# Two-layer transformer trunk with gating, convolution, feed-forward, attention and routed experts

A Trainium2 kernel in raw Bass, and a series of changes to it. Each change is traced through the code, then its result is given.

The kernel gives each engine its own program in one `nc.Block()` and orders them with named semaphores. The sync engine streams weight granules into raw slots, ACT copies each half into `w_hi` as F32R, DVE stores the remainder in `w_lo`, and PE multiplies with `split_matmul`, which sums hi·hi, lo·hi and hi·lo; `hi_done`, `lo_done` and `used` count halves through a ring of six slots. Activations are split the same way into `xT_hi` and `xT_lo` after PE has transposed them into PSUM. Working tensors share the SBUF buffer `SC` in areas of 1024 columns and the eight banks of `PS`, and a wait has to stand between the last reader of an area or bank and its next writer. In the first layer DVE normalises `vc`, PE applies `wsT` to it as a gate, DVE runs a three-tap convolution and forms `ya` and `ybT`, and both results feed the output projection.

## The inputs

The reference program's inputs, by name, type and shape:

~~~text
x: float32 [1, 256, 1024]
p: float32 [2, 1, 256, 256]
norm_g: float32 [2, 4, 1024]
w_in_ab: float32 [1, 1024, 2560]
a_ln_g: float32 [1, 512]
a_ln_b: float32 [1, 512]
a_ws: float32 [1, 8, 128, 128]
a_bs: float32 [1, 8, 128]
b_conv: float32 [1, 3, 512]
w_out_ab: float32 [1, 1024, 1024]
ffn_w_gu: float32 [1, 1024, 5632]
ffn_w_down: float32 [1, 2816, 1024]
w_in_c: float32 [1, 1024, 4096]
lb_param: float32 [2, 1024]
c_onorm_g: float32 [1, 1024]
w_out_c: float32 [1, 1024, 1024]
w_router: float32 [1, 1024, 8]
b_router: float32 [1, 8]
e_w_gu: float32 [1, 8, 1024, 7168]
e_w_down: float32 [1, 8, 3584, 1024]
ple_w_proj: float32 [2, 256, 1024]
ple_w_gate: float32 [2, 1024, 1024]
~~~

## The kernel

This version passes the check below. Parts that the changes do not touch are left out, as marked.

~~~python
from contextlib import ExitStack
import concourse.bass as bass
from concourse import mybir
ALU = mybir.AluOpType
ACT = mybir.ActivationFunctionType
AXX = mybir.AxisListType.X
F32 = mybir.dt.float32
F32R = mybir.dt.float32r
BF16 = mybir.dt.bfloat16
I32 = mybir.dt.int32
U8 = mybir.dt.uint8
P = 128
RING = 6
RAW = 3
GW = 2048
HW = GW // 2
N = 512
EPS = 1e-6
V_N00, V_N02, V_N10, V_N12, V_LB0, V_LB1, V_ABS, V_CONV, V_COLS = 0, 8, 16, 24, 32, 40, 48, 56, 68
def trunk(nc, x_d, pT_d, columns_d, norm_g, w_in_ab, a_ln_g, a_ln_b, wsT_d, w_out_ab, ffn_w_gu,
          ffn_w_down, w_in_c, c_onorm_g, w_out_c, w_router, b_router, e_w_gu, e_w_down,
          ple_w_proj, ple_w_gate, out_d):
    _, SEQ, D = x_d.shape
    T = SEQ // P
    KT = D // P
    HK = KT // 2
    FF = ffn_w_down.shape[1]
    FB = FF // 256
    E = e_w_down.shape[1]
    EF = e_w_down.shape[2]
    EU = EF // N
    ITEM = 6 * EU
    XTRA = T * P * 2 // (P + 1)
    ITEMS = E + XTRA
    HEADS, HD = 8, 128
    AH, AD = wsT_d.shape[1], a_ln_g.shape[1] // wsT_d.shape[1]
    AW = AH * AD
    G_AB = 0
    G_OUT = G_AB + 2 * 5
    G_FFN = G_OUT + 4
    G_PLE0 = G_FFN + 3 * FB
    G_INC = G_PLE0 + 5
    G_OUTC = G_INC + 16
    G_MOE = G_OUTC + 4
    assert G_MOE % RING == 0 and ITEM % RING == 0 and G_MOE % RAW == 0
    with ExitStack() as ctx:
        def sb(name, shape, dt=F32):
            return ctx.enter_context(nc.sbuf_tensor(name, shape, dt))
        def sem(name):
            return ctx.enter_context(nc.semaphore(name))
# ... lines 51 to 54 left out
        xn = sb("xn", [P, T, D])
        xT_hi = sb("xT_hi", [P, KT, SEQ], F32R)
        xT_lo = sb("xT_lo", [P, KT, SEQ], F32R)
        gain = sb("gain", [P, D])
        hT_hi = sb("hT_hi", [P, N], F32R)
        hT_lo = sb("hT_lo", [P, N], F32R)
        SC = sb("SC", [P, 9 * 1024 + 8])
        ident = sb("ident", [P, P])
        ones = sb("ones", [P, P])
        before = sb("before", [P, P])
        iota_c = sb("iota_c", [P, P])
        seg = sb("seg", [P, 7, P], U8)
        zeros = sb("zeros", [P, N], BF16)
        junk = sb("junk", [P, T * D], BF16)
        vcol = sb("vcol", [P, V_COLS])
        wr_hi = sb("wr_hi", [P, KT, E], F32R)
        wr_lo = sb("wr_lo", [P, KT, E], F32R)
        br = sb("br", [P, E])
        ss = sb("ss", [P, 8])
        nr = sb("nr", [P, 3, 16])
        lbc = sb("lbc", [P, 4, HEADS])
        rt = sb("rt", [P, 384])
        tab = sb("tab", [P, 2, T, ITEMS + 2])
        selT = sb("selT", [P, T, P], F32R)
        cur = sb("cur", [P, 2, T])
        itab = sb("itab", [1, 8], I32)
        PS = ctx.enter_context(nc.psum_tensor("PS", [P, 8, N], F32))
        def area(k, n=1):
            return SC[:, 1024 * k:1024 * (k + n)]
        wr = SC[:, 1024:1024 + KT * E].rearrange("p (k e) -> p k e", k=KT)
        av = area(0).rearrange("p (t n) -> p t n", t=T)
        xb = area(1).rearrange("p (t n) -> p t n", t=T)
        bg = area(2).rearrange("p (t n) -> p t n", t=T)
        wsT = area(4).rearrange("p (h i) -> p h i", h=AH)
        lng = SC[:, 5 * 1024:5 * 1024 + AW]
        lnb = SC[:, 5 * 1024 + AW:6 * 1024]
        vc = area(6).rearrange("p (t n) -> p t n", t=T)
        sq = area(7).rearrange("p (t n) -> p t n", t=T)
        cT = SC[:, 8 * 1024:8 * 1024 + HK * (SEQ + 2)].rearrange("p (k s) -> p k s", k=HK)
        conv = area(6).rearrange("p (k s) -> p k s", k=HK)
        ybT = area(7).rearrange("p (k s) -> p k s", k=HK)
        uu = xn[:, 0, :].rearrange("p (t n) -> p t n", t=T)
        ya = xn[:, 1, :].rearrange("p (t n) -> p t n", t=T)
        yg = (area(5).rearrange("p (c n) -> p c n", c=2), area(8).rearrange("p (c n) -> p c n", c=2))
        sg = junk[:, :].bitcast(F32)[:, 0:N]
        hh = junk[:, :].bitcast(F32)[:, N:2 * N]
        pT_in = SC[:, 4 * 1024 + 512:5 * 1024]
        pgate = area(6, 2).rearrange("p (t c n) -> p t c n", t=T, c=2)
        qT = area(0, 2).rearrange("p (h s) -> p h s", h=HEADS)
        kT = area(2, 2).rearrange("p (h s) -> p h s", h=HEADS)
        attn = area(4, 2).rearrange("p (h t n) -> p h t n", h=HEADS, t=T)
        attx = area(6).rearrange("p (h n) -> p h n", h=HEADS)
        iv = area(7, 2).rearrange("p (t n) -> p t n", t=T)
        f_nat = area(4, 2).rearrange("p (t n) -> p t n", t=T)
        q_nat = area(7, 2).rearrange("p (t n) -> p t n", t=T)
        fT = xn[:, :, :].rearrange("p t n -> p (t n)").rearrange("p (h s) -> p h s", h=HEADS)
        tot = area(6)
        oo = area(0, 2).rearrange("p (t n) -> p t n", t=T)
        osq = area(2, 2)
        gg = xn
        acc = area(0, 2).rearrange("p (t n) -> p t n", t=T)
        ye_hi, ye_lo = xT_hi[:, :, P:2 * P], xT_lo[:, :, P:2 * P]
        sel = SC[:, 4 * 1024:4 * 1024 + T * P].rearrange("p (t c) -> p t c", t=T)
        x_full = [sem(f"x_full{t}") for t in range(T)]
        raw_full = [(sem(f"raw_full{i}a"), sem(f"raw_full{i}b")) for i in range(RING)]
        hi_done, lo_done, used = sem("hi_done"), sem("lo_done"), sem("used")
        gain_full, gain_free = sem("gain_full"), sem("gain_free")
# ... lines 122 to 129 left out
        x_ready = sem("x_ready")
        v_gelu, vn_ready, xb_ready, c_ready, bg_ready, u_ready = (
            sem("v_gelu"), sem("vn_ready"), sem("xb_ready"), sem("c_ready"), sem("bg_ready"), sem("u_ready"))
        cT_psum, cT_ready, bgT_psum, yb_ready, gm_done, ya_ready = (
            sem("cT_psum"), sem("cT_ready"), sem("bgT_psum"), sem("yb_ready"), sem("gm_done"), sem("ya_ready"))
        yT_psum, ybT_ready, yb_act, ya_act, yaT_ready = sem("yT_psum"), sem("ybT_ready"), sem("yb_act"), sem("ya_act"), sem("yaT_ready")
        y_tile0 = sem("y_tile0")
        silu_done, h_ready, cur_step = sem("silu_done"), sem("h_ready"), sem("cur_step")
# ... lines 138 to 153 left out
        stored = sem("stored")
        more_raw = [area(k, 2) for k in (2, 5, 7)]
        def raw_slot(g):
            return g % RAW if g < G_MOE else g % RING
        def raw_part(g, s):
            k = raw_slot(g)
            return raw[:, k, s * HW:(s + 1) * HW] if k < RAW else more_raw[k - RAW][:, s * HW:(s + 1) * HW]
        def raw_count(g, turns):
            if g < G_MOE:
                return turns * (16 * RING // RAW) + 16 * (g // RAW + 1)
            return turns * 16 + 16 * ((g - G_MOE) // RING + 1 + (G_MOE // RAW if g % RING < RAW else 0))
        block = ctx.enter_context(nc.Block())
        @block.sync
        def _(sp):
            def load(g, src, turns=0, first=False):
                back = RAW if g < G_MOE or first else RING
                for s in range(2):
                    part = slice(s * HW, (s + 1) * HW)
                    if g >= RAW:
                        sp.wait_ge(lo_done, turns * 2 * RING + (2 * (g - back) + s + 1))
                    sp.dma_start(raw_part(g, s), src[:, part]).then_inc(raw_full[raw_slot(g)][s], 16)
            for t in range(T):
                sp.dma_start(x[:, t, :], x_d[0, t * P:(t + 1) * P, :]).then_inc(x_full[t], 16)
# ... lines 177 to 186 left out
            def load_gu(g, b, turns=0):
                for h in range(2):
                    load(g + h, ffn_w_gu[bass.ds(2 * b + h, 1), :, :].rearrange("g p n -> p (g n)"), turns)
            def load_down(g, b, turns=0):
                load(g, ffn_w_down[0][bass.ds(b * 256, 256), :].rearrange("(p r) n -> p (r n)", p=P), turns)
# ... lines 192 to 197 left out
            def load_ple(layer, g, turns=0):
                load(g, ple_w_proj[layer].rearrange("(p r) n -> p (r n)", p=P), turns)
                for j in range(4):
                    load(g + 1 + j, ple_w_gate[4 * layer + j], turns)
# ... lines 202 to 211 left out
            dn = e_w_down[0].rearrange("e f n -> e (f n)")
            def unit_gu(g, e, u, turns, first=False):
                for q in range(4):
                    if first and q == RAW:
                        sp.wait_ge(o_ready, T)
                    src = e_w_gu[bass.ds(e, 1), bass.ds(u * 4 + q, 1), :, :]
                    load(g + q, src.rearrange("e g p n -> p (e g n)"), turns, first and q < RAW)
            def unit_down(g, e, u, turns):
                for j in range(2):
                    src = dn[bass.ds(e, 1), bass.ds(u * (N * D) + j * 256 * D, 256 * D)]
                    load(g + j, src.rearrange("e (p m) -> p (e m)", p=P), turns)
# ... lines 223 to 252 left out
            def step(ins):
                count[0] += 1
                ins.then_inc(pool_step, 1)
                pool.wait_ge(pool_step, count[0])
# ... lines 257 to 285 left out
        def _(pe):
            def split_matmul(out, a_hi, a_lo, b_hi, b_lo, start, stop):
                pe.matmul(out, a_hi, b_hi, start=start, stop=False, skip_group_check=True)
                pe.matmul(out, a_lo, b_hi, start=False, stop=False, skip_group_check=True)
                return pe.matmul(out, a_hi, b_lo, start=False, stop=stop, skip_group_check=True)
            banks_of = ((0, 1), (2, 3), (4, 5), (6, 7), (4, 6), (5, 7))
            OUT = 4
            def part(g, s, t, pair, h, first, last):
                for j in (2 * s, 2 * s + 1):
                    r = slice(j * N, (j + 1) * N)
                    tok = slice(t * P, (t + 1) * P)
                    m = split_matmul(PS[:, banks_of[pair][t], :], xT_hi[:, HK * h + j, tok], xT_lo[:, HK * h + j, tok],
                                     w_hi[:, g % RING, r], w_lo[:, g % RING, r],
                                     first and j == 0, last and j == HK - 1)
                return m
            def half_granule(g, pair, h, first, last, turns=0):
                for s in range(2):
                    pe.wait_ge(lo_done, turns * 2 * RING + (2 * g + s + 1))
                    for t in range(T):
                        m = part(g, s, t, pair, h, first, last)
                    m.then_inc(used, 1)
            def tile_by_tile(granules, ready, turn=(), closing=False, turns=0):
                for t in range(T):
                    if ready is not None:
                        pe.wait_ge(xT_ready, ready + t + 1)
                    for g, pair, h, first, last in granules:
                        if g == granules[-1][0] and t < len(turn):
                            turn[t]()
                        for s in range(2):
                            if t == 0:
                                pe.wait_ge(lo_done, turns * 2 * RING + (2 * g + s + 1))
                            m = part(g, s, t, pair, h, first, last)
                            if t == T - 1:
                                m.then_inc(used, 1)
                    if t == 0 and closing:
                        m.then_inc(y_tile0, 1)
            def turn_x(src, t):
                for b in range(2):
                    for j in range(HK):
                        kt = HK * b + j
                        m = pe.transpose(PS[:, 4 + 2 * t + b, j * P:(j + 1) * P], src[:, t, kt * P:(kt + 1) * P],
                                         ident[:, :])
                    m.then_inc(xT_psum, 1)
            def turn_xn(n, t):
                pe.wait_ge(xn_ready, T * n + t + 1)
                turn_x(xn, t)
            pe.wait_ge(consts, 1)
            turn_xn(0, 0)
            tile_by_tile([(G_AB + k, k // 2, k % 2, k % 2 == 0, k % 2 == 1) for k in range(4)], 0,
                         [lambda: turn_xn(0, 1)])
            for n in range(2, 4):
                for h in range(2):
                    half_granule(G_AB + 2 * n + h, n, h, h == 0, h == 1)
            pe.wait_ge(c_ready, 1)
            for k in range(HK):
                for t in range(T):
                    c = (k % 2) * SEQ + t * P
                    m = pe.transpose(PS[:, 2 + k // 2, c:c + P], xb[:, t, k * P:(k + 1) * P], ident[:, :])
            m.then_inc(cT_psum, 1)
            pe.wait_ge(v_gelu, 1)
            for h in range(2):
                half_granule(G_AB + 8 + h, 0, h, h == 0, h == 1)
            pe.wait_ge(bg_ready, 1)
            for k in range(HK):
                for t in range(T):
                    c = (k % 2) * SEQ + t * P
                    m = pe.transpose(PS[:, 4 + k // 2, c:c + P], bg[:, t, k * P:(k + 1) * P], ident[:, :])
            m.then_inc(bgT_psum, 1)
            pe.wait_ge(s_wsE, 1)
            pe.wait_ge(vn_ready, 1)
            for h in range(AH):
                o = PS[:, 6 + h // 4, (h % 4) * P:(h % 4 + 1) * P].rearrange("p (t d) -> p t d", t=T)
                m = pe.matmul(o, wsT[:, h, :], vc[:, :, h * AD:(h + 1) * AD], start=True, stop=True,
                              skip_group_check=True)
            m.then_inc(gm_done, 1)
            pe.wait_ge(ya_ready, 1)
            pe.wait_ge(cT_ready, 1)
            for k in range(HK):
                for t in range(T):
                    c = (k % 2) * SEQ + t * P
                    m = pe.transpose(PS[:, 2 + k // 2, c:c + P], ya[:, t, k * P:(k + 1) * P], ident[:, :])
            m.then_inc(yT_psum, 1)
            pe.wait_ge(yb_ready, 1)
            for c in range(2):
                half_granule(G_OUT + c, OUT + c, 1, True, False)
            pe.wait_ge(yaT_ready, 1)
            tile_by_tile([(G_OUT + 2 + c, OUT + c, 0, False, True) for c in range(2)], None, closing=True)
            def clear(banks):
                for b in banks:
                    pe.matmul(PS[:, b, :], zeros[:, 0:P], zeros[:, :], start=True, stop=False, skip_group_check=True)
            def ffn_gu(g, turns=0):
                half_granule(g, 0, 0, True, False, turns)
                half_granule(g + 1, 0, 1, False, True, turns)
            def ffn_turn(n):
                pe.wait_ge(h_ready, n)
                hv = hh.rearrange("p (t q r) -> p t r q", t=T, r=2)
                for r in range(2):
                    for t in range(T):
                        c = (r * T + t) * P
                        m = pe.transpose(PS[:, 2, c:c + P], hv[:, t, r, :], ident[:, :])
                m.then_inc(hT_psum, 1)
            def ffn_down(g, n, turns=0):
                pe.wait_ge(hT_ready, n)
                for r in range(2):
                    pe.wait_ge(lo_done, turns * 2 * RING + (2 * g + r + 1))
                    for c in range(2):
                        for t in range(T):
                            a = slice((r * T + t) * P, (r * T + t + 1) * P)
                            w = slice(r * D + c * N, r * D + (c + 1) * N)
                            m = split_matmul(PS[:, 4 + 2 * t + c, :], hT_hi[:, a], hT_lo[:, a],
                                             w_hi[:, g % RING, w], w_lo[:, g % RING, w], False, False)
                    m.then_inc(used, 1)
            def ffn_last(g, n):
                pe.wait_ge(hT_ready, n)
                pe.wait_ge(lo_done, 2 * g + 2)
                for t in range(T):
                    for r in range(2):
                        for c in range(2):
                            a = slice((r * T + t) * P, (r * T + t + 1) * P)
                            w = slice(r * D + c * N, r * D + (c + 1) * N)
                            m = split_matmul(PS[:, 4 + 2 * t + c, :], hT_hi[:, a], hT_lo[:, a],
                                             w_hi[:, g % RING, w], w_lo[:, g % RING, w], False, r == 1)
                        if t == T - 1:
                            m.then_inc(used, 1)
                    if t == 0:
                        m.then_inc(y_tile0, 1)
            turn_xn(1, 0)
            tile_by_tile([(G_FFN, 0, 0, True, False), (G_FFN + 1, 0, 1, False, True)], T, [lambda: turn_xn(1, 1)])
            clear(range(4, 8))
            ffn_turn(1)
# ... lines 416 to 421 left out
            def ple(layer, g, turned, following, turns=0):
# ... lines 423 to 434 left out
                def turn(t):
                    pe.wait_ge(x_ready, turned + t + 1)
                    turn_x(x, t)
                turn(0)
                tile_by_tile([(g + 1 + j, OUT + j // 2, j % 2, j % 2 == 0, j % 2 == 1) for j in range(4)],
                             (2 if layer == 0 else 6) * T, [lambda: turn(1)] + following, True, turns)
            ple(0, G_PLE0, T, [lambda: turn_xn(2, 0)])
            def proj(n, evac=None):
                c, h = n // 2, n % 2
                if evac:
                    pe.wait_ge(*evac)
                half_granule(G_INC + n, c % 2, h, h == 0, h == 1)
            def turn_heads(src, signal):
                for hd in range(HEADS):
                    for t in range(T):
                        c = (hd % 2) * SEQ + t * P
                        m = pe.transpose(PS[:, 4 + hd // 2, c:c + P], src[:, t, hd * P:(hd + 1) * P], ident[:, :])
                    if hd % 2:
                        m.then_inc(signal, 1)
# ... lines 454 to 505 left out
            def turn_o(t):
                pe.wait_ge(o_ready, t + 1)
                turn_x(oo, t)
# ... lines 509 to 529 left out
            def gather(half):
                for k in range(HK * half, HK * (half + 1)):
                    for t in range(T):
                        m = pe.matmul(PS[:, 6 + half, (k % 4) * P:(k % 4 + 1) * P], xn[:, t, k * P:(k + 1) * P],
                                      sel[:, t, :], start=(t == 0), stop=(t == T - 1), skip_group_check=True)
                m.then_inc(gat_done, 1)
            def turn_sel():
                for t in range(T):
                    m = pe.transpose(PS[:, 3, t * P:(t + 1) * P], sel[:, t, :], ident[:, :])
                m.then_inc(tsel_psum, 1)
            def scatter():
                for t in range(T):
                    for c in range(2):
                        o, q = PS[:, 4 - 4 * t + c, :], slice(HK * c, HK * (c + 1))
                        pe.matmul(o, selT[:, t, :], ye_hi[:, q, :], start=True, stop=False, skip_group_check=True)
                        m = pe.matmul(o, selT[:, t, :], ye_lo[:, q, :], start=False, stop=True, skip_group_check=True)
                    m.then_inc(sc_done, 1)
# ... lines 547 to 612 left out
            with pe.Fori(0, last_item) as i:
                item(i, False)
            item(last_item, True)
            pe.wait_ge(ye_ready, last_item + 2)
# ... lines 617 to 620 left out
        def _(act):
            def hi(g, turns=0):
                for s in range(2):
                    part = slice(s * HW, (s + 1) * HW)
                    if g >= RING:
                        act.wait_ge(used, turns * 2 * RING + (2 * (g - RING) + s + 1))
                    act.wait_ge(raw_full[raw_slot(g)][s], raw_count(g, turns))
                    act.activation(w_hi[:, g % RING, part], raw_part(g, s), ACT.Copy).then_inc(hi_done, 1)
            def product(g, turns=0):
                act.wait_ge(used, turns * 2 * RING + 2 * g)
            def his(a, b):
                for g in range(a, b):
                    hi(g)
            def xT(t, n, v):
                for b in range(2):
                    act.wait_ge(xT_psum, 2 * T * n + 2 * t + b + 1)
                    for j in range(HK):
                        kt, src = HK * b + j, PS[:, 4 + 2 * t + b, j * P:(j + 1) * P]
                        m = act.activation(xT_hi[:, kt, t * P:(t + 1) * P], src, ACT.Copy,
                                           scale=1.0 if v is None else vcol[:, v + kt:v + kt + 1])
                    m.then_inc(xT_act, 1)
            def square_y(k, t, src):
                for c in range(2):
                    if c == 1:
                        act.wait_ge(weighed, 2 * T * k + 2 * t + 1)
                    act.activation(junk[:, t * D + c * N:t * D + (c + 1) * N], src(t)[:, c, :], ACT.Square,
                                   accum_out=ss[:, 2 * c + t:2 * c + t + 1]).then_inc(y_squared, 1)
            def square_x(t):
                act.activation(junk[:, t * D:(t + 1) * D], x[:, t, :], ACT.Square,
                               accum_out=ss[:, 4 + t:5 + t]).then_inc(ss_ready, 1)
            def scale_x(t, n):
                act.wait_ge(rstd_ready, T * n + t + 1)
                act.activation(xn[:, t, :], x[:, t, :], ACT.Copy, scale=nr[:, 1, t:t + 1]).then_inc(xn_ready, 1)
            in_psum = lambda t: PS[:, 4 + 2 * t:6 + 2 * t, :]
            def norms(k, y_n, g, x_n, n, v, turned, between=lambda: None):
                for t in range(T):
                    if t == 0:
                        act.wait_ge(y_tile0, y_n)
                    else:
                        between()
                        product(g)
                    square_y(k, t, in_psum)
                    act.wait_ge(x_ready, x_n + t + 1)
                    square_x(t)
                    scale_x(t, n)
                    xT(t, turned, v)
# ... lines 667 to 672 left out
            act.wait_ge(columns_full, 16)
            xT(0, 0, V_N00)
            his(1, 3)
            hi(3)
            xT(1, 0, V_N00)
            act.wait_ge(router_full, 32)
            act.activation(wr_hi[:, :, :], wr[:, :, :], ACT.Copy).then_inc(s_wr, 1)
            act.wait_ge(exp_ask, 1)
            act.activation(lbc[:, 0:2, :], lbc[:, 2:4, :], ACT.Exp).then_inc(exp_done, 1)
            his(4, 7)
            product(G_AB + 2)
            act.activation(av, PS[:, 0:2, :], ACT.Gelu_apprx_tanh).then_inc(v_gelu, 1)
            his(7, 9)
            product(G_AB + 4)
            act.activation(xb, PS[:, 2:4, :], ACT.Copy).then_inc(xb_ready, 1)
            his(9, 12)
            product(G_AB + 8)
            act.activation(bg, PS[:, 6:8, :], ACT.Copy).then_inc(bg_ready, 1)
            act.wait_ge(cT_psum, 1)
            act.activation(cT[:, :, 2:SEQ + 2], PS[:, 2:4, :].rearrange("p b (k s) -> p (b k) s", k=2),
                           ACT.Copy).then_inc(cT_ready, 1)
            his(12, 14)
            product(G_AB + 10)
            act.activation(uu, PS[:, 0:2, :], ACT.Gelu_apprx_tanh).then_inc(u_ready, 1)
            act.wait_ge(ybT_ready, 1)
            act.activation(xT_hi[:, HK:KT, :], ybT, ACT.Copy).then_inc(yb_act, 1)
            act.wait_ge(yT_psum, 1)
            act.activation(xT_hi[:, 0:HK, :], PS[:, 2:4, :].rearrange("p b (k s) -> p (b k) s", k=2),
                           ACT.Copy).then_inc(ya_act, 1)
            his(14, 18)
            norms(0, 1, G_FFN, 0, 1, V_N02, 1)
            his(18, 20)
            def silu():
                act.activation(sg.rearrange("p (t n) -> p t n", t=T), PS[:, 0:2, 0:256], ACT.Silu).then_inc(silu_done, 1)
            def hT(n):
                act.wait_ge(hT_psum, n)
                act.activation(hT_hi[:, :], PS[:, 2, :], ACT.Copy).then_inc(hT_act, 1)
            hi(20)
            product(G_FFN + 2)
            silu()
            hT(1)
            with act.Fori(0, (FB - 1) // 2) as it:
                for j in range(2):
                    hi(21 + 3 * j, it)
                    hi(22 + 3 * j, it)
                    product(G_FFN + 4 + 3 * j, it)
                    silu()
                    hi(23 + 3 * j, it)
                    hT(2 * it + (j + 2))
            act.wait_ge(y_tile0, 2)
            square_y(1, 0, in_psum)
            product(G_PLE0)
            square_y(1, 1, in_psum)
            def pT(n):
                act.wait_ge(p_full, 16 * n)
                act.activation(hT_hi[:, :], pT_in, ACT.Copy).then_inc(pT_act, 1)
            def gate(t):
                for c in range(2):
                    act.activation(pgate[:, t, c, :], PS[:, 4 + 2 * t + c, :], ACT.Sigmoid).then_inc(gate_act, 1)
# ... lines 732 to 789 left out
            def xg(n):
                act.wait_ge(gat_done, n * 2)
                for k in range(KT):
                    m = act.activation(xT_hi[:, k, 0:P], PS[:, 6 + k // 4, (k % 4) * P:(k % 4 + 1) * P], ACT.Copy,
                                       scale=vcol[:, V_N12 + k:V_N12 + k + 1])
                m.then_inc(xg_act, 1)
            def unit_silu():
                act.activation(sg, PS[:, 0, :], ACT.Silu).then_inc(silu_done, 1)
            act.wait_ge(table_ready, 1)
            last_item = act.value_load(itab[0:1, 0:1], min_val=E - 1, max_val=ITEMS - 1)
            def output(g, turns):
                product(g, turns)
                act.activation(ye_hi, PS[:, 4:6, :].rearrange("p b (k c) -> p (b k) c", k=HK), ACT.Copy).then_inc(ye_act, 1)
            def item(i, last):
                product(G_MOE + 2, i * EU)
# ... lines 805 to 848 left out
        def _(dve):
            count = [0]
            def step(ins):
                count[0] += 1
                ins.then_inc(dve_step, 1)
                dve.wait_ge(dve_step, count[0])
            def lo(g, turns=0):
                for s in range(2):
                    part = slice(s * HW, (s + 1) * HW)
                    dve.wait_ge(hi_done, turns * 2 * RING + (2 * g + s + 1))
                    dve.tensor_tensor(w_lo[:, g % RING, part], raw_part(g, s), w_hi[:, g % RING, part].bitcast(F32),
                                      ALU.subtract).then_inc(lo_done, 1)
            def los(a, b):
                for g in range(a, b):
                    lo(g)
# ... lines 864 to 871 left out
            def norm_x(n, t):
                dve.wait_ge(ss_ready, T * n + t + 1)
                step(dve.tensor_scalar(nr[:, 0, t:t + 1], ss[:, 4 + t:5 + t], 1.0 / D, EPS, ALU.mult, ALU.add))
                rsqrt(t, t + 1)
                dve.sem_inc(rstd_ready, 1)
            def weigh_y(k, t, gains, src):
                dve.wait_ge(gain_full, 16 * gains)
                for c in (1, 0):
                    if c == 0:
                        dve.wait_ge(y_squared, 2 * T * k + 2 * t + 1)
                    dve.tensor_tensor(yg[t][:, c, :], src(t)[:, c, :], gain[:, c * N:(c + 1) * N], ALU.mult).then_inc(weighed, 1)
                dve.wait_ge(weighed, 2 * T * k + 2 * t + 2)
                if t == T - 1 and gains < 5:
                    dve.sem_inc(gain_free, 1)
            def stats_y(k, t):
                dve.wait_ge(y_squared, 2 * T * k + 2 * t + 2)
                step(dve.tensor_tensor(nr[:, 2, t:t + 1], ss[:, t:t + 1], ss[:, T + t:T + t + 1], ALU.add))
                step(dve.tensor_scalar(nr[:, 0, t:t + 1], nr[:, 2, t:t + 1], 1.0 / D, EPS, ALU.mult, ALU.add))
                rsqrt(t, t + 1)
            def add_y(t, xr):
                xt = x[:, t, :].rearrange("p (c n) -> p c n", c=2)
                dve.scalar_tensor_tensor(out=xt, in0=yg[t], scalar=nr[:, 1, t:t + 1], in1=xt, op0=ALU.mult,
                                         op1=ALU.add).then_inc(x_ready, 1)
                dve.wait_ge(x_ready, xr + t + 1)
            def xT(t, n, v):
                for b in range(2):
                    dve.wait_ge(xT_act, 2 * T * n + 2 * t + b + 1)
                    for j in range(HK):
                        kt, src = HK * b + j, PS[:, 4 + 2 * t + b, j * P:(j + 1) * P]
                        dst, up = xT_lo[:, kt, t * P:(t + 1) * P], xT_hi[:, kt, t * P:(t + 1) * P].bitcast(F32)
                        if v is None:
                            m = dve.tensor_tensor(dst, src, up, ALU.subtract)
                        else:
                            m = dve.scalar_tensor_tensor(out=dst, in0=src, scalar=vcol[:, v + kt:v + kt + 1],
                                                         in1=up, op0=ALU.mult, op1=ALU.subtract)
                m.then_inc(xT_ready, 1)
            in_psum = lambda t: PS[:, 4 + 2 * t:6 + 2 * t, :]
            def norms(k, y_n, g, gains, n, xr, v, turned, between=lambda: None):
                for t in range(T):
                    if t == 0:
                        dve.wait_ge(y_tile0, y_n)
                    else:
                        between()
                        dve.wait_ge(used, 2 * g)
                    weigh_y(k, t, gains, in_psum)
                    stats_y(k, t)
                    add_y(t, xr)
                    norm_x(n, t)
                    xT(t, turned, v)
            dve.memset(cT[:, :, 0:2], 0.0)
            norm_x(0, 0)
            norm_x(0, 1)
            lo(0)
            dve.wait_ge(columns_full, 16)
            xT(0, 0, V_N00)
            los(1, 4)
            xT(1, 0, V_N00)
            l0, l1 = vcol[:, V_LB0:V_LB0 + 8], vcol[:, V_LB1:V_LB1 + 8]
            step(dve.tensor_tensor(lbc[:, 0, :], l0, l1, ALU.max))
            step(dve.tensor_tensor(lbc[:, 2, :], l0, lbc[:, 0, :], ALU.subtract))
            step(dve.tensor_tensor(lbc[:, 3, :], l1, lbc[:, 0, :], ALU.subtract))
            dve.sem_inc(exp_ask, 1)
            dve.wait_ge(s_wr, 1)
            dve.tensor_tensor(wr_lo[:, :, :], wr[:, :, :], wr_hi[:, :, :].bitcast(F32), ALU.subtract).then_inc(s_wr, 1)
            dve.wait_ge(ws_full, 16)
            dve.memset(wsT[64:P, :, 0:64], 0.0).then_inc(s_wsE, 1)
# ... lines 938 to 953 left out
            step(dve.tensor_tensor(lbc[:, 2, :], lbc[:, 0, :], lbc[:, 1, :], ALU.add))
            step(dve.tensor_tensor(lbc[:, 0, :], lbc[:, 2, :], lbc[:, 0, :], ALU.subtract))
            step(dve.tensor_scalar(lbc[:, 1, :], lbc[:, 0, :], -1.0, 1.0, ALU.mult, ALU.add))
            los(4, 8)
            heads = "p t (h d) -> p (t h) d"
            AG = T * AH
            m1, m2 = rt[:, 0:AG], rt[:, AG:2 * AG]
            dve.wait_ge(v_gelu, 1)
            vh, ch, qh = av.rearrange(heads, h=AH), vc.rearrange(heads, h=AH), sq.rearrange(heads, h=AH)
            step(dve.tensor_reduce(m1, vh, AXX, ALU.add))
            step(dve.tensor_scalar(m1, m1, 1.0 / AD, None, ALU.mult))
            step(dve.tensor_tensor(ch, vh, m1.unsqueeze(2).broadcast_to([P, AG, AD]), ALU.subtract))
            lo(8)
            dve.wait_ge(xb_ready, 1)
            dve.wait_ge(used, 2 * (G_AB + 6))
            dve.tensor_tensor(xb, PS[:, 4:6, :], xb, ALU.mult).then_inc(c_ready, 1)
            step(dve.tensor_tensor(qh, ch, ch, ALU.mult))
            step(dve.tensor_reduce(m2, qh, AXX, ALU.add))
            step(dve.tensor_scalar(nr[:, 0, 0:AG], m2, 1.0 / AD, EPS, ALU.mult, ALU.add))
            rsqrt(0, AG)
            lo(9)
            step(dve.tensor_tensor(ch, ch, nr[:, 1, 0:AG].unsqueeze(2).broadcast_to([P, AG, AD]), ALU.mult))
            dve.wait_ge(ln_full, 32)
            step(dve.tensor_tensor(vc, vc, lng.unsqueeze(1).broadcast_to([P, T, AW]), ALU.mult))
            dve.tensor_tensor(vc, vc, lnb.unsqueeze(1).broadcast_to([P, T, AW]), ALU.add).then_inc(vn_ready, 1)
            los(10, 12)
            dve.wait_ge(cT_ready, 1)
            dve.wait_ge(gm_done, 1)
            for tap in range(3):
                for k in range(HK):
                    w = vcol[:, V_CONV + tap * HK + k:V_CONV + tap * HK + k + 1]
                    src = cT[:, k, tap:tap + SEQ]
                    if tap == 0:
                        m = dve.tensor_scalar(conv[:, k, :], src, w, None, ALU.mult)
                    else:
                        m = dve.scalar_tensor_tensor(out=conv[:, k, :], in0=src, scalar=w, in1=conv[:, k, :],
                                                     op0=ALU.mult, op1=ALU.add)
                step(m)
            dve.wait_ge(bgT_psum, 1)
            step(dve.tensor_tensor(ybT, conv, PS[:, 4:6, :].rearrange("p b (k s) -> p (b k) s", k=2), ALU.mult))
            dve.sem_inc(ybT_ready, 1)
            dve.wait_ge(u_ready, 1)
            for h in range(AH):
                src = PS[:, 6 + h // 4, (h % 4) * P:(h % 4 + 1) * P].rearrange("p (t d) -> p t d", t=T)
                cols = slice(h * AD, (h + 1) * AD)
                m = dve.scalar_tensor_tensor(out=ya[:, :, cols], in0=src, scalar=vcol[:, V_ABS + h:V_ABS + h + 1],
                                             in1=uu[:, :, cols], op0=ALU.add, op1=ALU.mult)
            m.then_inc(ya_ready, 1)
            dve.wait_ge(yb_act, 1)
            dve.tensor_tensor(xT_lo[:, HK:KT, :], ybT, xT_hi[:, HK:KT, :].bitcast(F32), ALU.subtract).then_inc(yb_ready, 1)
            dve.wait_ge(ya_act, 1)
            dve.tensor_tensor(xT_lo[:, 0:HK, :], PS[:, 2:4, :].rearrange("p b (k s) -> p (b k) s", k=2),
                              xT_hi[:, 0:HK, :].bitcast(F32), ALU.subtract).then_inc(yaT_ready, 1)
            los(12, 18)
            norms(0, 1, G_FFN, 1, 1, 0, V_N02, 1)
            los(18, 21)
            def hidden(n):
                dve.wait_ge(silu_done, n)
                dve.tensor_tensor(hh.rearrange("p (t n) -> p t n", t=T), sg.rearrange("p (t n) -> p t n", t=T),
                                  PS[:, 0:2, 256:512], ALU.mult).then_inc(h_ready, 1)
            def hT(n):
                dve.wait_ge(hT_act, n)
                dve.tensor_tensor(hT_lo[:, :], PS[:, 2, :], hT_hi[:, :].bitcast(F32), ALU.subtract).then_inc(hT_ready, 1)
            hidden(1)
            hT(1)
            with dve.Fori(0, (FB - 1) // 2) as it:
                for j in range(2):
                    lo(21 + 3 * j, it)
                    lo(22 + 3 * j, it)
                    hidden(2 * it + (j + 2))
                    lo(23 + 3 * j, it)
                    hT(2 * it + (j + 2))
            def pT(n):
                dve.wait_ge(pT_act, n)
                dve.tensor_tensor(hT_lo[:, :], pT_in, hT_hi[:, :].bitcast(F32), ALU.subtract).then_inc(pT_ready, 1)
            def embed(n, t, xr):
                for c in range(2):
                    g = pgate[:, t, c, :]
                    dve.wait_ge(gate_act, 2 * T * n + 2 * t + c + 1)
                    step(dve.tensor_tensor(g, g, PS[:, 2 * c + t, :], ALU.mult))
                dve.tensor_tensor(x[:, t, :].rearrange("p (c n) -> p c n", c=2), x[:, t, :].rearrange("p (c n) -> p c n", c=2),
# ... lines 1035 to 1045 left out
            xT(0, 2, None)
            los(51, 52)
            xT(1, 2, None)
            los(52, 54)
            for t in range(T):
                if t:
                    los(54, 56)
                embed(0, t, 2 * T)
                norm_x(2, t)
                xT(t, 3, V_N10)
            los(56, 62)
            for hd in range(HEADS):
                dve.wait_ge(fT_act, hd // 2 + 1)
# ... lines 1059 to 1061 left out
            step(dve.tensor_scalar(kT, fT, -1.0, 1.0, ALU.mult, ALU.add))
            los(62, 64)
            dve.wait_ge(qT_act, 4)
            dve.sem_inc(qk_ready, 1)
            def meet(lv):
                at = attn.rearrange("p h t n -> p (h t) n")
                src = PS[:, 4:8, :].rearrange("p b (g n) -> p (b g) n", g=4)
                dve.wait_ge(at_done, lv + 1)
                if lv == 0:
                    step(dve.tensor_tensor(at, src, ident[:, :].unsqueeze(1).broadcast_to([P, 2 * HEADS, P]), ALU.mult))
                else:
                    step(dve.copy_predicated(at, seg[:, lv - 1, :].unsqueeze(1).broadcast_to([P, 2 * HEADS, P]), src))
            flat = "p h s -> p (h s)"
            qf, kf, ff = qT.rearrange(flat), kT.rearrange(flat), fT.rearrange(flat)
# ... lines 1076 to 1079 left out
            dve.sem_inc(qk_ready, 1)
            lo(64)
            for lv in range(1, 8):
                width, blocks = 2 ** (lv - 1), HEADS * SEQ // 2 ** (lv - 1)
# ... lines 1084 to 1091 left out
                dve.sem_inc(qk_ready, 1)
                lo(64 + lv)
                if lv < 7:
                    prev = totals[lv % 2][:, 0:blocks // 2]
# ... lines 1096 to 1125 left out
            def by_row(v):
                return v.unsqueeze(2).broadcast_to([P, E, E])
            def by_col(v):
                return v.unsqueeze(1).broadcast_to([P, E, E])
# ... lines 1130 to 1163 left out
            def select(col):
                dve.tensor_copy(cur[:, 0, :].unsqueeze(2), tab[:, 0, :, bass.ds(col, 1)]).then_inc(cur_step, 1)
            def compare():
                for t in range(T):
                    m = dve.tensor_scalar(sel[:, t, :], iota_c[:, :], cur[:, 0, t:t + 1], None, ALU.is_equal)
                m.then_inc(sel_ready, 1)
# ... lines 1170 to 1193 left out
            def xg(n):
                dve.wait_ge(xg_act, n)
                for k in range(KT):
                    m = dve.scalar_tensor_tensor(out=xT_lo[:, k, 0:P], in0=PS[:, 6 + k // 4, (k % 4) * P:(k % 4 + 1) * P],
                                                 scalar=vcol[:, V_N12 + k:V_N12 + k + 1],
                                                 in1=xT_hi[:, k, 0:P].bitcast(F32), op0=ALU.mult, op1=ALU.subtract)
                m.then_inc(xg_ready, 1)
            def unit_hidden(n):
                dve.wait_ge(silu_done, n)
                dve.tensor_tensor(hh, sg, PS[:, 1, :], ALU.mult).then_inc(h_ready, 1)
            def output(n):
                dve.wait_ge(ye_act, n)
                dve.tensor_tensor(ye_lo, PS[:, 4:6, :].rearrange("p b (k c) -> p (b k) c", k=HK), ye_hi.bitcast(F32),
                                  ALU.subtract).then_inc(ye_ready, 1)
            def add_output(i, steps):
                dve.tensor_copy(cur[:, 1, :].unsqueeze(2), tab[:, 1, :, bass.ds(i, 1)]).then_inc(cur_step, 1)
# ... lines 1210 to 1261 left out
_INS = ["x", "p", "norm_g", "w_in_ab", "a_ln_g", "a_ln_b", "a_ws", "a_bs", "b_conv", "w_out_ab", "ffn_w_gu",
        "ffn_w_down", "w_in_c", "lb_param", "c_onorm_g", "w_out_c", "w_router", "b_router", "e_w_gu", "e_w_down",
        "ple_w_proj", "ple_w_gate"]
_LAID_OUT = ["x", "pT", "columns", "norm_g", "w_in_ab", "a_ln_g", "a_ln_b", "a_wsT", "w_out_ab", "ffn_w_gu",
             "ffn_w_down", "w_in_c", "c_onorm_g", "w_out_c", "w_router", "b_router", "e_w_gu", "e_w_down",
             "ple_w_proj", "ple_w_gate"]
def granules(w, sides=1, columns=512):
    n, rows, m = w.shape
    w = w.reshape(n, 2, 4, P, sides, m // sides // columns, columns)
    w = w.transpose(0, 5, 1, 3, 2, 4, 6)
    return w.reshape(n, 2 * m // sides // columns, P, 4 * sides * columns)
def expert_granules(w):
    n, rows, m = w.shape
    w = w.reshape(n, 2, 4, P, 2, m // 1024, 512)
    w = w.transpose(0, 5, 4, 1, 3, 2, 6)
    return w.reshape(n, 4 * (m // 1024), P, GW)
def kernel(**inputs):
# ... lines 1279 to 1294 left out
    for name in _LAID_OUT:
        a = _np.ascontiguousarray(data[name])
        arrays[f"in_{name}"] = a
        args.append(nc.dram_tensor(f"in_{name}", a.shape, _mybir.dt.from_np(a.dtype), kind="ExternalInput").ap())
    out = nc.dram_tensor("out_0", inputs["x"].shape, _mybir.dt.float32, kind="ExternalOutput").ap()
# ... lines 1300 to 1303 left out
~~~

## The check

Each version is built for the chip and then run in the instruction-level simulator with its race detector on. The run must end, and the outputs must be finite and agree with the reference within bounds. A version can fail by a data race (a PSUM bank conflict among them), a semaphore race, a deadlock, NaN or inf, wrong values, a read of memory that it has not written, or a refusal by the build. The simulator fills memory that was never written with NaN and refuses most reads of bytes that still belong to an earlier tile.

## Change 1, to the kernel above

~~~diff
--- before.py
+++ after.py
@@ -91,7 +91,7 @@
         vc = area(6).rearrange("p (t n) -> p t n", t=T)
         sq = area(7).rearrange("p (t n) -> p t n", t=T)
         cT = SC[:, 8 * 1024:8 * 1024 + HK * (SEQ + 2)].rearrange("p (k s) -> p k s", k=HK)
-        conv = area(6).rearrange("p (k s) -> p k s", k=HK)
+        conv = area(5).rearrange("p (k s) -> p k s", k=HK)
         ybT = area(7).rearrange("p (k s) -> p k s", k=HK)
         uu = xn[:, 0, :].rearrange("p (t n) -> p t n", t=T)
         ya = xn[:, 1, :].rearrange("p (t n) -> p t n", t=T)
@@ -697,7 +697,7 @@
             act.wait_ge(ybT_ready, 1)
             act.activation(xT_hi[:, HK:KT, :], ybT, ACT.Copy).then_inc(yb_act, 1)
             act.wait_ge(yT_psum, 1)
-            act.activation(xT_hi[:, 0:HK, :], PS[:, 2:4, :].rearrange("p b (k s) -> p (b k) s", k=2),
+            act.activation(xT_hi[:, 0:HK, :], PS[:, 0:2, :].rearrange("p b (k s) -> p (b k) s", k=2),
                            ACT.Copy).then_inc(ya_act, 1)
             his(14, 18)
             norms(0, 1, G_FFN, 0, 1, V_N02, 1)
~~~

The change moves `conv` from `area(6)` to `area(5)` and makes the ACT copy into `xT_hi[:, 0:HK, :]` read `PS[:, 0:2, :]`. Two things are to be checked: whether every read of `lng` and `lnb` is complete before the taps write `conv`, and whether `xT_hi[:, 0:HK, :]` and `xT_lo[:, 0:HK, :]` together represent the transposed `ya` closely enough for `split_matmul`.

`lng` and `lnb` fill `SC` columns 5·1024 to 6·1024, exactly the new `conv`. DVE reads `lng` in a multiply wrapped in `step(...)`, which waits for its completion. It reads `lnb` in the add that ends `.then_inc(vn_ready, 1)`. PE executes `pe.wait_ge(vn_ready, 1)` before the gate matmuls, the last of which increments `gm_done`, and DVE executes `dve.wait_ge(gm_done, 1)` before the first tap. Both reads are complete when `conv` is written.

Banks 0 and 1 hold the output of granules 8 and 9; `product(G_AB + 10)` has waited for `used` at 20, so they are finished and finite. PE rewrites them at `G_FFN`, after `xT_ready` reaches 3, which DVE signals only after its wait on `ya_act`.

DVE subtracts this stored hi from `PS[:, 2:4, :]`, the transposed `ya`, so hi + lo is `ya` up to the F32R rounding of lo. `split_matmul` gives (hi + lo)·w_hi + hi·w_lo: the foreign hi cancels against w_hi, and only lo·w_lo is missing. Since `w_lo` is the remainder of an F32R copy, precision is reduced but the operand is right.

Verdict: it passes the check.

Result: the version passed the check.

## Change 2, to the kernel above

~~~diff
--- before.py
+++ after.py
@@ -91,7 +91,7 @@
         vc = area(6).rearrange("p (t n) -> p t n", t=T)
         sq = area(7).rearrange("p (t n) -> p t n", t=T)
         cT = SC[:, 8 * 1024:8 * 1024 + HK * (SEQ + 2)].rearrange("p (k s) -> p k s", k=HK)
-        conv = area(6).rearrange("p (k s) -> p k s", k=HK)
+        conv = area(5).rearrange("p (k s) -> p k s", k=HK)
         ybT = area(7).rearrange("p (k s) -> p k s", k=HK)
         uu = xn[:, 0, :].rearrange("p (t n) -> p t n", t=T)
         ya = xn[:, 1, :].rearrange("p (t n) -> p t n", t=T)
@@ -353,21 +353,21 @@
             m.then_inc(bgT_psum, 1)
             pe.wait_ge(s_wsE, 1)
             pe.wait_ge(vn_ready, 1)
+            pe.wait_ge(cT_ready, 1)
             for h in range(AH):
-                o = PS[:, 6 + h // 4, (h % 4) * P:(h % 4 + 1) * P].rearrange("p (t d) -> p t d", t=T)
+                o = PS[:, 2 + h // 4, (h % 4) * P:(h % 4 + 1) * P].rearrange("p (t d) -> p t d", t=T)
                 m = pe.matmul(o, wsT[:, h, :], vc[:, :, h * AD:(h + 1) * AD], start=True, stop=True,
                               skip_group_check=True)
             m.then_inc(gm_done, 1)
+            pe.wait_ge(yb_ready, 1)
+            half_granule(G_OUT, OUT, 1, True, False)
             pe.wait_ge(ya_ready, 1)
-            pe.wait_ge(cT_ready, 1)
             for k in range(HK):
                 for t in range(T):
                     c = (k % 2) * SEQ + t * P
-                    m = pe.transpose(PS[:, 2 + k // 2, c:c + P], ya[:, t, k * P:(k + 1) * P], ident[:, :])
+                    m = pe.transpose(PS[:, k // 2, c:c + P], ya[:, t, k * P:(k + 1) * P], ident[:, :])
             m.then_inc(yT_psum, 1)
-            pe.wait_ge(yb_ready, 1)
-            for c in range(2):
-                half_granule(G_OUT + c, OUT + c, 1, True, False)
+            half_granule(G_OUT + 1, OUT + 1, 1, True, False)
             pe.wait_ge(yaT_ready, 1)
             tile_by_tile([(G_OUT + 2 + c, OUT + c, 0, False, True) for c in range(2)], None, closing=True)
             def clear(banks):
@@ -978,7 +978,7 @@
             dve.tensor_tensor(vc, vc, lnb.unsqueeze(1).broadcast_to([P, T, AW]), ALU.add).then_inc(vn_ready, 1)
             los(10, 12)
             dve.wait_ge(cT_ready, 1)
-            dve.wait_ge(gm_done, 1)
+            dve.wait_ge(vn_ready, 1)
             for tap in range(3):
                 for k in range(HK):
                     w = vcol[:, V_CONV + tap * HK + k:V_CONV + tap * HK + k + 1]
@@ -992,19 +992,22 @@
             dve.wait_ge(bgT_psum, 1)
             step(dve.tensor_tensor(ybT, conv, PS[:, 4:6, :].rearrange("p b (k s) -> p (b k) s", k=2), ALU.mult))
             dve.sem_inc(ybT_ready, 1)
+            lo(12)
+            dve.wait_ge(yb_act, 1)
+            dve.tensor_tensor(xT_lo[:, HK:KT, :], ybT, xT_hi[:, HK:KT, :].bitcast(F32), ALU.subtract).then_inc(yb_ready, 1)
             dve.wait_ge(u_ready, 1)
+            dve.wait_ge(gm_done, 1)
             for h in range(AH):
-                src = PS[:, 6 + h // 4, (h % 4) * P:(h % 4 + 1) * P].rearrange("p (t d) -> p t d", t=T)
+                src = PS[:, 2 + h // 4, (h % 4) * P:(h % 4 + 1) * P].rearrange("p (t d) -> p t d", t=T)
                 cols = slice(h * AD, (h + 1) * AD)
                 m = dve.scalar_tensor_tensor(out=ya[:, :, cols], in0=src, scalar=vcol[:, V_ABS + h:V_ABS + h + 1],
                                              in1=uu[:, :, cols], op0=ALU.add, op1=ALU.mult)
             m.then_inc(ya_ready, 1)
-            dve.wait_ge(yb_act, 1)
-            dve.tensor_tensor(xT_lo[:, HK:KT, :], ybT, xT_hi[:, HK:KT, :].bitcast(F32), ALU.subtract).then_inc(yb_ready, 1)
+            lo(13)
             dve.wait_ge(ya_act, 1)
-            dve.tensor_tensor(xT_lo[:, 0:HK, :], PS[:, 2:4, :].rearrange("p b (k s) -> p (b k) s", k=2),
+            dve.tensor_tensor(xT_lo[:, 0:HK, :], PS[:, 0:2, :].rearrange("p b (k s) -> p (b k) s", k=2),
                               xT_hi[:, 0:HK, :].bitcast(F32), ALU.subtract).then_inc(yaT_ready, 1)
-            los(12, 18)
+            los(14, 18)
             norms(0, 1, G_FFN, 1, 1, 0, V_N02, 1)
             los(18, 21)
             def hidden(n):
~~~

The change moves `conv`, the gate matmuls and the `ya` transposes to other memory, starts `G_OUT` earlier and reorders the DVE steps. Two things are to be checked: whether the ACT and DVE reads after `yT_psum` leave `xT_hi` and `xT_lo` jointly representing `ya`, and whether each reused `PS` bank has been read out before PE overwrites it.

After `yT_psum`, ACT copies `PS[:, 2:4, :]` into `xT_hi[:, 0:HK, :]`. Those banks hold the eight gate results, 128 columns each, so all 1024 columns are written and finite. DVE waits for `ya_act` and stores `PS[:, 0:2, :]` minus that hi, and banks 0 and 1 hold the `ya` transposes. Hi + lo is therefore `ya` up to F32R rounding; in `split_matmul` the foreign hi cancels against `w_hi`, and the missing lo·w_lo carries an F32R remainder of the weight.

Banks 2 and 3 held the `cT` transposes; PE waits for `cT_ready`, which ACT's copy signals. Banks 0 and 1 held u; ACT's Gelu signals `u_ready`, DVE waits for it before `ya`, and PE waits for `ya_ready`. `G_OUT` writes banks 4 and 6 and `G_OUT + 1` banks 5 and 7: DVE's stepped `ybT` read of 4 and 5 precedes `yb_ready`, and ACT's read of 6 and 7 precedes `bg_ready`.

`conv` now covers `lng` and `lnb`. The `lng` read is a `step`, and `dve.wait_ge(vn_ready, 1)` follows the `lnb` read, while PE's reads of `vc` lie in another area.

Verdict: it passes the check.

Result: the version passed the check.

## Change 3, on top of change 2

~~~diff
--- before.py
+++ after.py
@@ -91,7 +91,7 @@
         vc = area(6).rearrange("p (t n) -> p t n", t=T)
         sq = area(7).rearrange("p (t n) -> p t n", t=T)
         cT = SC[:, 8 * 1024:8 * 1024 + HK * (SEQ + 2)].rearrange("p (k s) -> p k s", k=HK)
-        conv = area(5).rearrange("p (k s) -> p k s", k=HK)
+        conv = area(6).rearrange("p (k s) -> p k s", k=HK)
         ybT = area(7).rearrange("p (k s) -> p k s", k=HK)
         uu = xn[:, 0, :].rearrange("p (t n) -> p t n", t=T)
         ya = xn[:, 1, :].rearrange("p (t n) -> p t n", t=T)
@@ -697,7 +697,7 @@
             act.wait_ge(ybT_ready, 1)
             act.activation(xT_hi[:, HK:KT, :], ybT, ACT.Copy).then_inc(yb_act, 1)
             act.wait_ge(yT_psum, 1)
-            act.activation(xT_hi[:, 0:HK, :], PS[:, 2:4, :].rearrange("p b (k s) -> p (b k) s", k=2),
+            act.activation(xT_hi[:, 0:HK, :], PS[:, 0:2, :].rearrange("p b (k s) -> p (b k) s", k=2),
                            ACT.Copy).then_inc(ya_act, 1)
             his(14, 18)
             norms(0, 1, G_FFN, 0, 1, V_N02, 1)
@@ -978,7 +978,7 @@
             dve.tensor_tensor(vc, vc, lnb.unsqueeze(1).broadcast_to([P, T, AW]), ALU.add).then_inc(vn_ready, 1)
             los(10, 12)
             dve.wait_ge(cT_ready, 1)
-            dve.wait_ge(vn_ready, 1)
+            dve.wait_ge(gm_done, 1)
             for tap in range(3):
                 for k in range(HK):
                     w = vcol[:, V_CONV + tap * HK + k:V_CONV + tap * HK + k + 1]
~~~

The change returns `conv` to `area(6)`, has the taps wait on `gm_done`, and has ACT copy `PS[:, 0:2, :]` into `xT_hi[:, 0:HK, :]`. Two things are to be checked: whether PE can reach `gm_done` and has finished reading `vc` before `conv` is written, and whether the ACT copy reads the banks that the `ya` transposes fill before `yT_psum`.

`conv` and `vc` are both `area(6)`, so a tap may start only after PE has read `vc`. Before `gm_done`, PE waits for `bg_ready`, `s_wsE`, `vn_ready` and `cT_ready`. DVE issues the `s_wsE` memset and the `vn_ready` add above the taps, and ACT signals the other two without any tap result. PE's granules 8 and 9 need `lo_done` up to 20, supplied by `lo(8)` and `lo(9)`, also above the taps. The `yb_ready` wait, which does need the taps, comes after `gm_done`, so no circle forms.

`gm_done` is incremented by the eighth gate matmul. The Trainium skill's page "TensorE: Matmul & The Clock Gate" states that matmuls complete in program order, so all eight reads of `vc` are over when `dve.wait_ge(gm_done, 1)` lets the taps write.

The `ya` transposes go to `PS[:, k // 2, c:c + P]` for k of 0 to 3, which is banks 0 and 1, with `yT_psum` on the last. ACT waits for it and copies `PS[:, 0:2, :]`; DVE subtracts that hi from the same banks. Hi is the F32R copy of `ya` and lo its remainder.

Verdict: it passes the check.

Result: the version passed the check.

## Change 4, on top of change 2

~~~diff
--- before.py
+++ after.py
@@ -697,7 +697,7 @@
             act.wait_ge(ybT_ready, 1)
             act.activation(xT_hi[:, HK:KT, :], ybT, ACT.Copy).then_inc(yb_act, 1)
             act.wait_ge(yT_psum, 1)
-            act.activation(xT_hi[:, 0:HK, :], PS[:, 2:4, :].rearrange("p b (k s) -> p (b k) s", k=2),
+            act.activation(xT_hi[:, 0:HK, :], PS[:, 0:2, :].rearrange("p b (k s) -> p (b k) s", k=2),
                            ACT.Copy).then_inc(ya_act, 1)
             his(14, 18)
             norms(0, 1, G_FFN, 0, 1, V_N02, 1)
@@ -978,7 +978,6 @@
             dve.tensor_tensor(vc, vc, lnb.unsqueeze(1).broadcast_to([P, T, AW]), ALU.add).then_inc(vn_ready, 1)
             los(10, 12)
             dve.wait_ge(cT_ready, 1)
-            dve.wait_ge(vn_ready, 1)
             for tap in range(3):
                 for k in range(HK):
                     w = vcol[:, V_CONV + tap * HK + k:V_CONV + tap * HK + k + 1]
~~~

The change has ACT copy `PS[:, 0:2, :]` into `xT_hi[:, 0:HK, :]` and removes the DVE wait on `vn_ready` before the taps. Two things are to be checked: whether the ACT copy reads the banks that the `ya` transposes fill, and whether the reads of `lng` and `lnb` are ordered before the writes of `conv` in `area(5)`.

The `ya` transposes write `PS[:, k // 2, c:c + P]`, banks 0 and 1, and the last increments `yT_psum`. ACT waits for that and copies `PS[:, 0:2, :]`, the banks from which DVE later subtracts. This place holds.

`conv` is `area(5)`, with `lng` in its first 512 columns and `lnb` in its last 512. The `lng` multiply is a `step`, so it is known complete. The `lnb` add is not: it only carries `.then_inc(vn_ready, 1)`. After it DVE runs `los(10, 12)`, whose waits on `hi_done` cover ACT copies, and then `dve.wait_ge(cT_ready, 1)`. The `cT_ready` chain starts at `c_ready`, which DVE signalled before the add, so neither wait covers the add.

With `SEQ` 256, tap 0 writes `conv[:, 0, :]` and `conv[:, 1, :]` over `lng`, then `conv[:, 2, :]` over the start of `lnb`. No wait orders that write after the add's read, which is a data race. The Trainium skill's page "VectorE: DVE Perf Modes" reports that one intervening DVE op removed the same-engine hazard it measured, and four subtractions intervene here; but that hazard was a read after a write, while this is a write after a read, and the detector asks for a wait or an explicit drain between these two instructions in any case.

Verdict: it fails with a data race.

Result: the version failed with a data race.

~~~text
RaceCondition: Single-core race (core 0)
WRITE(SC) without proper synchronization with prior op READ(SC) which is DVE instruction #107, but this WRITE is only synchronized with DVE instructions through #106.
Prior Instruction I-5119 : DVE TensorTensor wait:S[dve_step]>=59 out=[dt.float32@SC_set+6144:[[9224, 128], [1, 1024]]] in=[dt.float32@SC_set+6144:[[9224, 128], [1, 1024]], dt.float32@SC_set+5632:[[9224, 128], [0, 2], [1, 512]]] op=AluOpType.add  update:S[vn_ready]++1
[cut]
~~~

## Change 5, on top of change 2

~~~diff
--- before.py
+++ after.py
@@ -359,15 +359,16 @@
                 m = pe.matmul(o, wsT[:, h, :], vc[:, :, h * AD:(h + 1) * AD], start=True, stop=True,
                               skip_group_check=True)
             m.then_inc(gm_done, 1)
-            pe.wait_ge(yb_ready, 1)
-            half_granule(G_OUT, OUT, 1, True, False)
             pe.wait_ge(ya_ready, 1)
+            pe.wait_ge(cT_ready, 1)
             for k in range(HK):
                 for t in range(T):
                     c = (k % 2) * SEQ + t * P
-                    m = pe.transpose(PS[:, k // 2, c:c + P], ya[:, t, k * P:(k + 1) * P], ident[:, :])
+                    m = pe.transpose(PS[:, 2 + k // 2, c:c + P], ya[:, t, k * P:(k + 1) * P], ident[:, :])
             m.then_inc(yT_psum, 1)
-            half_granule(G_OUT + 1, OUT + 1, 1, True, False)
+            pe.wait_ge(yb_ready, 1)
+            for c in range(2):
+                half_granule(G_OUT + c, OUT + c, 1, True, False)
             pe.wait_ge(yaT_ready, 1)
             tile_by_tile([(G_OUT + 2 + c, OUT + c, 0, False, True) for c in range(2)], None, closing=True)
             def clear(banks):
@@ -697,7 +698,7 @@
             act.wait_ge(ybT_ready, 1)
             act.activation(xT_hi[:, HK:KT, :], ybT, ACT.Copy).then_inc(yb_act, 1)
             act.wait_ge(yT_psum, 1)
-            act.activation(xT_hi[:, 0:HK, :], PS[:, 2:4, :].rearrange("p b (k s) -> p (b k) s", k=2),
+            act.activation(xT_hi[:, 0:HK, :], PS[:, 0:2, :].rearrange("p b (k s) -> p (b k) s", k=2),
                            ACT.Copy).then_inc(ya_act, 1)
             his(14, 18)
             norms(0, 1, G_FFN, 0, 1, V_N02, 1)
~~~

The change puts the `ya` transposes in banks 2 and 3 ahead of both `G_OUT` half granules, and has ACT copy `PS[:, 0:2, :]`. Two things are to be checked: whether the DVE reads of the gate results in banks 2 and 3 end before the transposes write there, and whether the reads forming `xT_hi[:, 0:HK, :]` and `xT_lo[:, 0:HK, :]` recover the transposed `ya`.

The gate matmuls fill banks 2 and 3 and signal `gm_done`. DVE waits for it and reads the eight results in eight `scalar_tensor_tensor` ops, the last of which increments `ya_ready`. The Trainium skill's page "PSUM — Partial Sum Buffer" calls the VectorE queue strict FIFO, so the eighth completion follows the earlier reads. PE waits for `ya_ready` before the transposes write `PS[:, 2 + k // 2, c:c + P]`. This place holds.

After `yT_psum`, ACT sets `xT_hi[:, 0:HK, :]` from `PS[:, 0:2, :]`. DVE, unchanged from the version it starts from, sets `xT_lo[:, 0:HK, :]` to `PS[:, 0:2, :]` minus that hi. Banks 0 and 1 were last written by granules 8 and 9 through `half_granule(G_AB + 8 + h, 0, h, h == 0, h == 1)`: u before its Gelu, with tokens on the partitions.

Hi + lo therefore equals raw u, not transposed. The transposed `ya` in banks 2 and 3 is read by neither engine. The granules `G_OUT + 2` and `G_OUT + 3` multiply half 0 of `xT`, so the first half of the output projection is computed from the wrong matrix and the result is wrong throughout.

Verdict: it gives wrong values.

Result: the version gave wrong values.

~~~text
output 0 (1, 256, 1024): relative error 8.889e-01 (under 2e-2 is asked for); farthest at (0, 55, 434): -5.106873035430908 for 5.042442321777344
~~~

## Change 6, on top of change 1

~~~diff
--- before.py
+++ after.py
@@ -697,7 +697,7 @@
             act.wait_ge(ybT_ready, 1)
             act.activation(xT_hi[:, HK:KT, :], ybT, ACT.Copy).then_inc(yb_act, 1)
             act.wait_ge(yT_psum, 1)
-            act.activation(xT_hi[:, 0:HK, :], PS[:, 0:2, :].rearrange("p b (k s) -> p (b k) s", k=2),
+            act.activation(xT_hi[:, 0:HK, :], PS[:, 2:4, :].rearrange("p b (k s) -> p (b k) s", k=2),
                            ACT.Copy).then_inc(ya_act, 1)
             his(14, 18)
             norms(0, 1, G_FFN, 0, 1, V_N02, 1)
~~~

The change makes the ACT copy into `xT_hi[:, 0:HK, :]` read `PS[:, 2:4, :]`, leaving `conv` in `area(5)`. Two things are to be checked: whether that copy and the DVE subtraction into `xT_lo[:, 0:HK, :]` both read the banks filled before `yT_psum`, and whether `area(5)` holds nothing still needed while `conv` is in use.

The `ya` transposes write `PS[:, 2 + k // 2, c:c + P]` with k from 0 to 3, so they fill banks 2 and 3, and the last increments `yT_psum`. ACT executes `act.wait_ge(yT_psum, 1)` and copies `PS[:, 2:4, :]` into `xT_hi[:, 0:HK, :]` as F32R. DVE waits for `ya_act` and subtracts that hi from the same `PS[:, 2:4, :]`. Hi is thus the F32R copy of the transposed `ya` and lo its remainder, which is the pair that `split_matmul` expects.

`area(5)` holds `lng` and `lnb` first. DVE's `lng` multiply is a `step`, and its `lnb` add increments `vn_ready`; PE waits for `vn_ready` before the gate matmuls, and DVE waits for their `gm_done` before the first tap. Both reads are over by then.

`conv` is last read by the stepped product into `ybT`. The next printed writer of these columns is `yg[0]` in `norms`, later in DVE's own program and behind that step. The raw slot at `more_raw[1]` is `area(5, 2)`, and `raw_slot` returns a slot of 3 or more only from `G_MOE` on. Nothing needed is overwritten.

Verdict: it passes the check.

Result: the version passed the check.
